# A change to a kernel

A Trainium2 kernel in Tile. Each change is traced through the code before it is run; then its result is given, and at the end why.

## The inputs

From the reference program:

~~~python
D_MODEL = 1024
BATCH = 1
SEQ = 1024
DEPTH = 1
D_MIX = D_MODEL
D_POOL = D_MIX // 2
POOL_WINDOWS = (2, 4, 8, 16)
N_POOL_GROUPS = len(POOL_WINDOWS)
POOL_GROUP = D_POOL // N_POOL_GROUPS
HEAD_DIM = 64
D_ATTN = D_MIX - D_POOL
N_HEADS = D_ATTN // HEAD_DIM
N_KV_HEADS = 2
GQA_GROUP = N_HEADS // N_KV_HEADS
D_KV = N_KV_HEADS * HEAD_DIM
WINDOW = 128
BLOCK = 128
IN_WIDTHS = (D_POOL, D_POOL, D_ATTN, D_KV, D_KV, D_ATTN)
D_IN = sum(IN_WIDTHS)
EPS = 1e-6
NEG_INF = -1e30
kernel_name = "hybrid_pool_swa_sink_parallel_heads"
_drawn_inputs = setup_inputs
def setup_inputs(seed: int = 0) -> dict:
    key = jax.random.key(seed)
    ks = jax.random.split(key, 9)
    x = jax.random.normal(ks[0], (BATCH, SEQ, D_MODEL), jnp.float32)
    w_in = jax.random.normal(ks[1], (DEPTH, D_MODEL, D_IN), jnp.float32) * D_MODEL ** -0.5
    pool_w = jax.random.normal(ks[2], (DEPTH, N_POOL_GROUPS, POOL_GROUP, POOL_GROUP), jnp.float32) * POOL_GROUP ** -0.5
    pool_scale = 1.0 + 0.1 * jax.random.normal(ks[3], (DEPTH, D_POOL), jnp.float32)
    attn_sinks = 0.5 * jax.random.normal(ks[4], (DEPTH, N_HEADS), jnp.float32)
    w_out = jax.random.normal(ks[5], (DEPTH, D_MIX, D_MODEL), jnp.float32) * D_MIX ** -0.5
    norm_pre = 1.0 + 0.1 * jax.random.normal(ks[6], (DEPTH, D_MODEL), jnp.float32)
    norm_post = 1.0 + 0.1 * jax.random.normal(ks[7], (DEPTH, D_MODEL), jnp.float32)
    return {"x": x, "w_in": w_in, "pool_w": pool_w, "pool_scale": pool_scale,
            "attn_sinks": attn_sinks, "w_out": w_out, "norm_pre": norm_pre, "norm_post": norm_post}
def setup_inputs(seed=0):
    import zlib
    import numpy as np
    out = dict(_drawn_inputs(seed))
    spreads = {}
    factors = {'attn_sinks': 5.971}
    for name, (base, spread) in spreads.items():
        noise = np.random.default_rng([zlib.crc32(name.encode()), seed]).standard_normal(out[name].shape)
        drawn = base * np.exp(spread * noise) if base else spread * noise
        out[name] = __import__('jax').numpy.asarray(drawn.astype(out[name].dtype))
    for name, factor in factors.items():
        out[name] = (out[name] * factor).astype(out[name].dtype)
    return out
~~~

## The kernel

This version passes the check below.

~~~python
from contextlib import ExitStack
import concourse.bass as bass
import concourse.tile as tile
from concourse import mybir
from concourse._compat import with_exitstack
from concourse.masks import make_identity
F16 = mybir.dt.float16
F32 = mybir.dt.float32
BF16 = mybir.dt.bfloat16
I32 = mybir.dt.int32
U16 = mybir.dt.uint16
AF = mybir.ActivationFunctionType
ALU = mybir.AluOpType
ENG = mybir.EngineType
AX = mybir.AxisListType
PSUM = bass.MemoryType.PSUM
P = 128
S = 1024
D = 1024
KT = D // P
NB = S // P
HD = 64
EPS = 1e-6
NEG = -1e30
WINDOWS = (2, 4, 8, 16)
PAD = 16
EXP_MASK = 0x7F800000
PASSES = ((0, 0), (0, 1), (1, 0))
@with_exitstack
def trunk(ctx: ExitStack, tc, x, w_in, pool_w, pool_scale, attn_sinks, w_out, norm_pre, norm_post, out):
    nc = tc.nc
    x = x[0]
    out = out[0]
    w_in = w_in[0].rearrange("(kt p) n -> p kt n", p=P)
    w_out = w_out[0]
    const = ctx.enter_context(tc.tile_pool(name="const", bufs=1))
    big = ctx.enter_context(tc.tile_pool(name="big", bufs=1))
    raw_pool = ctx.enter_context(tc.tile_pool(name="raw", bufs=4))
    hl_pool = ctx.enter_context(tc.tile_pool(name="hl", bufs=6))
    t4 = ctx.enter_context(tc.tile_pool(name="t4", bufs=8))
    t2 = ctx.enter_context(tc.tile_pool(name="t2", bufs=8))
    small = ctx.enter_context(tc.tile_pool(name="small", bufs=4))
    att = tc.alloc_tile_pool(name="att", bufs=1)
    ps_acc = ctx.enter_context(tc.tile_pool(name="ps_acc", bufs=2, space=PSUM))
    ps_b = ctx.enter_context(tc.tile_pool(name="ps_b", bufs=4, space=PSUM))
    ps_pv = ctx.enter_context(tc.tile_pool(name="ps_pv", bufs=1, space=PSUM))
    ps_sp = ctx.enter_context(tc.tile_pool(name="ps_sp", bufs=1, space=PSUM))
    def col(name, bufs=None):
        return small.tile([P, 1], F32, tag=name, name=name, bufs=bufs)
    def work(name):
        return t4.tile([P, S + 8], F32, tag="t4", name=name)[:, :S]
    def half_of(half):
        return slice(half * 512, (half + 1) * 512)
    def block_of(n):
        return slice(n * P, (n + 1) * P)
    def bank(name, n=512):
        return ps_b.tile([P, 512], F32, tag="b", name=name)[:, :n]
    def pow2_of(absmax, p, s, e):
        nc.vector.tensor_scalar(
            p.bitcast(I32), absmax.bitcast(I32), EXP_MASK, None, op0=ALU.bitwise_and
        )
        nc.vector.tensor_scalar(p, p, 2.0**-40, 2.0**-e, op0=ALU.max, op1=ALU.mult)
        nc.vector.reciprocal(s, p)
    def spread(m):
        t = ps_sp.tile([P, 512], F32, tag="sp", name="spread")[:, :P]
        nc.tensor.transpose(t, m.broadcast_to([P, P]), ident)
        return t
    def widest(t):
        a = col("amall")
        nc.vector.tensor_reduce(a, t, axis=AX.X, op=ALU.max)
        return a
    def abssum(src, junk, m):
        nc.scalar.activation(junk, src, AF.Abs, accum_out=m)
    def split(src, s, hi, lo, eng=nc.vector):
        nc.scalar.activation(hi, src, AF.Copy, scale=s)
        eng.scalar_tensor_tensor(lo, src, s, hi, op0=ALU.mult, op1=ALU.subtract)
    V, K = ("v", 0), ("k", 0)
    QS, PGS, US, AGS = ([(kind, c) for c in range(4)] for kind in ("q", "pg", "u", "ag"))
    order = [K] + QS + PGS + US + AGS
    first_slot = {}
    for group, s0 in (([K] + QS, 0), (PGS, 10), (US, 18), (AGS, 26)):
        for i, ch in enumerate(group):
            first_slot[ch] = s0 + i
    slots = []
    for group in ([K] + QS, PGS, US, AGS):
        slots += [(ch, half) for half in range(2) for ch in group]
    def cols_of(kind, c):
        if kind == "u":
            return [(c * P, P)]
        if kind == "pg":
            return [(512 + c * P, P)]
        if kind == "q":
            return [(1024 + c * HD, HD), (1024 + 256 + c * HD, HD)]
        if kind == "k":
            return [(1536, P)]
        if kind == "v":
            return [(1664, P)]
        return [(1792 + c * HD, HD), (1792 + 256 + c * HD, HD)]
    raws = {}
    def load_w(ch):
        t = raw_pool.tile([P, KT, P], F32, tag="raw", name="wraw")
        o = 0
        for c0, n in cols_of(*ch):
            nc.sync.dma_start(t[:, :, o : o + n], w_in[:, :, c0 : c0 + n])
            o += n
        raws[ch] = t
    x_tiles = {}
    def load_x(tt):
        t = work(f"x{tt}")
        nc.sync.dma_start(t, x[block_of(tt), :])
        x_tiles[tt] = t
    def load_wo(k):
        t = work("woraw")
        if k < 4:
            nc.sync.dma_start(t, w_out[block_of(k), :])
        else:
            for kv in range(2):
                r0 = 512 + (k - 4 + 4 * kv) * HD
                nc.sync.dma_start(t[kv * HD : (kv + 1) * HD, :], w_out[r0 : r0 + HD, :])
        return t
    grow = const.tile([P, D], F32, name="grow")
    pre = work("pre")[:1, :]
    ones = const.tile([1, P], F32, name="ones")
    nc.vector.memset(ones, 1.0)
    ident = const.tile([P, P], F32, name="ident")
    make_identity(nc, ident)
    mhalf = const.tile([P, 1], F32, name="mhalf")
    nc.gpsimd.memset(mhalf, -0.5)
    hT = big.tile([P, 2, KT, S], F16, name="hT")
    cat = big.tile([P, KT, S], F32, name="cat")
    qT = att.tile([P, 2, 4, S], F16, name="qT")
    kT = att.tile([P, 2, S], F16, name="kT")
    vst = att.tile([P, 2, NB, P], F16, name="vst")
    gsc = const.tile([P, 1], F32, name="gsc")
    gsq = const.tile([P, 1], F32, name="gsq")
    def gains():
        m = small.tile([1, 1], F32, tag="gm", name="gm")
        nc.vector.tensor_reduce(m, pre, axis=AX.X, op=ALU.max, apply_absolute_value=True)
        rows = [bank("gain") for _ in range(3)]
        most = rows[2][:, :1]
        for half in range(2):
            nc.tensor.matmul(rows[half], ones, pre[:, half_of(half)], start=True, stop=True)
        nc.tensor.matmul(most, ones, m, start=True, stop=True)
        nc.vector.tensor_copy(grow[:, half_of(0)], rows[0])
        nc.vector.tensor_copy(grow[:, half_of(1)], rows[1])
        nc.vector.tensor_scalar(
            gsc.bitcast(I32), most.bitcast(I32), EXP_MASK, None, op0=ALU.bitwise_and
        )
        nc.vector.tensor_scalar(gsc, gsc, 2.0**-40, 2.0**-8, op0=ALU.max, op1=ALU.mult)
        nc.vector.tensor_scalar(gsq, gsc, gsc, 1.0 / D, op0=ALU.mult, op1=ALU.mult)
    whl, wp, bounds, spreads = {}, {}, {}, {}
    def bound_w(ch):
        whl[ch] = hl_pool.tile([P, 2, KT, P], F16, tag="hl", name="whl")
        m = col("as", 6)
        abssum(raws[ch], whl[ch][:, 0].bitcast(BF16), m)
        bounds[ch] = m
    def spread_w(chs):
        m = bounds.pop(chs[0])
        for ch in chs[1:]:
            nc.vector.tensor_tensor(m, m, bounds.pop(ch), op=ALU.max)
        spreads[chs] = spread(m)
    wu = {}
    halves = {}
    def scale_w(chs):
        a = widest(spreads.pop(chs))
        p, s = col("wp", 8), col("ws", 6)
        pow2_of(a, p, s, 14)
        u = small.tile([P, 1], F32, tag="wu", name="wu", bufs=10)
        nc.vector.tensor_tensor(u, p, gsc, op=ALU.mult)
        for ch in chs:
            wu[ch] = u
            halves[ch] = s
    def high_w(ch):
        nc.scalar.activation(whl[ch][:, 0], raws[ch], AF.Copy, scale=halves[ch])
    def low_w(ch):
        w, s = whl[ch], halves.pop(ch)
        nc.vector.scalar_tensor_tensor(
            w[:, 1], raws.pop(ch), s, w[:, 0], op0=ALU.mult, op1=ALU.subtract
        )
    rstds, h_tiles, flips = {}, {}, {}
    def norm_scan(tt):
        junk = t2.tile([P, 1024], BF16, tag="t2", name="junk")
        ss = col("ss")
        nc.scalar.activation(junk, x_tiles[tt], AF.Square, accum_out=ss)
        ms = col("ms")
        nc.vector.tensor_scalar(ms, ss, D * EPS, gsq, op0=ALU.add, op1=ALU.mult)
        rstds[tt] = col("rstd")
        nc.gpsimd.tensor_tensor(rstds[tt], ms, mhalf, op=ALU.pow)
    def norm_scale(tt):
        h = h_tiles[tt] = work(f"h{tt}")
        nc.vector.scalar_tensor_tensor(
            h, x_tiles.pop(tt), rstds.pop(tt), grow, op0=ALU.mult, op1=ALU.mult
        )
    def flip(tt):
        h = h_tiles.pop(tt)
        flips[tt] = [bank("tp") for _ in range(2)]
        for b in range(2):
            for i in range(4):
                nc.tensor.transpose(flips[tt][b][:, block_of(i)], h[:, block_of(4 * b + i)], ident)
    def land_hi(tt):
        for b, tp in enumerate(flips[tt]):
            nc.scalar.copy(
                hT[:, 0, 4 * b : 4 * b + 4, block_of(tt)], tp.rearrange("p (i t) -> p i t", t=P)
            )
    def land_lo(tt):
        for b, tp in enumerate(flips.pop(tt)):
            ks = slice(4 * b, 4 * b + 4)
            nc.vector.tensor_tensor(
                hT[:, 1, ks, block_of(tt)], tp.rearrange("p (i t) -> p i t", t=P),
                hT[:, 0, ks, block_of(tt)], op=ALU.subtract,
            )
    DOWN = 2.0**-19
    def products(acc, pairs):
        for i, (a, b) in enumerate(pairs):
            nc.tensor.matmul(acc, a, b, start=i == 0, stop=i == len(pairs) - 1)
    def v_tile(tt):
        w = whl[V]
        pv = bank("pv", P)
        products(pv, [
            (hT[:, b, k, block_of(tt)], w[:, a, k, :]) for a, b in PASSES for k in range(KT)
        ])
        split(pv, DOWN, vst[:, 0, tt, :], vst[:, 1, tt, :])
    def proj(ch, half, middle=None, early=None):
        w = whl[ch]
        acc = ps_acc.tile([P, 512], F32, tag="acc", name="acc")
        for k in range(KT):
            if k == 1 and early:
                early()
            if k == 4 and middle:
                middle()
            for i, (a, b) in enumerate(PASSES):
                nc.tensor.matmul(
                    acc, w[:, a, k, :], hT[:, b, k, half_of(half)],
                    start=k == 0 and i == 0, stop=k == KT - 1 and i == 2,
                )
        return acc
    sinks = const.tile([P, 8], F32, name="sinks")
    pscale = const.tile([P, 4], F32, name="pscale")
    pw = const.tile([P, 4, P], F32, name="pw")
    bias = const.tile([P, 8, P], BF16, name="bias")
    bias0 = const.tile([P, 8, P], BF16, name="bias0")
    own_key = const.tile([P, 2, P], BF16, name="own_key")
    invc = const.tile([P, 16], F32, name="invc")
    vo = const.tile([P, 1], F32, name="vo")
    ku = const.tile([P, 1], F32, name="ku")
    qu = const.tile([P, 4], F32, name="qu")
    wom = const.tile([P, KT], F32, name="wom")
    wop = const.tile([P, 1], F32, name="wop")
    wos = const.tile([P, 1], F32, name="wos")
    def load_constants():
        nc.sync.dma_start(sinks, attn_sinks[0:1, :].partition_broadcast(P))
        nc.sync.dma_start(pscale, pool_scale[0].rearrange("(g p) -> p g", p=P))
        nc.sync.dma_start(pw, pool_w[0].rearrange("g c d -> c g d"))
    def constants():
        cnt = const.tile([P, 16], F32, name="cnt")
        nc.gpsimd.iota(
            cnt, [[1, 16]], base=1, channel_multiplier=0, allow_small_or_imprecise_dtypes=True
        )
        nc.vector.reciprocal(invc, cnt)
        nc.gpsimd.memset(own_key, 1.0)
        nc.gpsimd.affine_select(
            own_key, own_key, pattern=[[0, 2], [-1, P]], compare_op=ALU.is_ge, fill=0.0,
            base=0, channel_multiplier=1,
        )
        near, far = (work(n)[:, :P] for n in ("near", "far"))
        for t, base in ((near, 0), (far, P)):
            nc.gpsimd.iota(
                t, [[-1, P]], base=base, channel_multiplier=1,
                allow_small_or_imprecise_dtypes=True,
            )
        nc.vector.copy_predicated(far, own_key[:, 0, :].bitcast(U16), near)
        for h in range(8):
            nc.gpsimd.tensor_scalar(
                bias[:, h, :], far, -(2.0 ** -(h + 1)), 0.0, op0=ALU.mult, op1=ALU.add
            )
        nc.gpsimd.affine_select(
            bias0, bias, pattern=[[0, 8], [-1, P]], compare_op=ALU.is_ge, fill=NEG,
            base=0, channel_multiplier=1,
        )
    att_sc, att_s, att_p, att_f, att_r, att_o = {}, {}, {}, {}, {}, {}
    def score_mm(n):
        k0 = 0 if n else 1
        for pr in range(2):
            banks = [bank("sc").rearrange("p (c b s) -> p c b s", c=2, b=2) for _ in range(2)]
            for ci in range(2):
                for i, (a, b) in enumerate(PASSES):
                    for kv in range(2):
                        rows = slice(kv * HD, (kv + 1) * HD)
                        nc.tensor.matmul(
                            banks[kv][:, ci, k0:, :],
                            qT[rows, a, 2 * pr + ci, block_of(n)],
                            kT[rows, b, (n - 1 + k0) * P : (n + 1) * P],
                            start=i == 0, stop=i == 2,
                        )
            att_sc[n, pr] = banks
    def score_land(n):
        st = t4.tile([P, S + 8], F32, tag="t4", name="st").rearrange("p (h s) -> p h s", h=8)
        nc.vector.tensor_copy(st[:, :, P], sinks)
        for pr in range(2):
            for kv, sc in enumerate(att_sc.pop((n, pr))):
                hs = slice(4 * kv + 2 * pr, 4 * kv + 2 * pr + 2)
                if n:
                    nc.vector.copy_predicated(sc[:, :, 0, :], own_key.bitcast(U16), sc[:, :, 1, :])
                nc.vector.scalar_tensor_tensor(
                    st[:, hs, :P], sc[:, :, 0 if n else 1, :], qu[:, 2 * pr : 2 * pr + 1],
                    (bias if n else bias0)[:, hs, :], op0=ALU.mult, op1=ALU.add,
                )
        negm = small.tile([P, 8], F32, tag="negm", name="negm")
        nc.vector.tensor_reduce(negm, st, axis=AX.X, op=ALU.max, negate=True)
        att_s[n] = (st, negm)
    def exps(n):
        st, negm = att_s[n]
        sums = small.tile([P, 8], F32, tag="sums", name="sums")
        for h in range(8):
            nc.scalar.activation(
                st[:, h, :], st[:, h, :], AF.Exp, bias=negm[:, h : h + 1],
                accum_out=sums[:, h : h + 1],
            )
        att_s[n] = (st, sums)
    def turn(n):
        st, sums = att_s.pop(n)
        ph = att.tile([P, 2, 8, P], F16, tag="ph", name="ph")
        nc.scalar.activation(ph[:, 0], st[:, :, :P], AF.Copy, scale=4096.0)
        att_f[n] = (st, sums, ph)
    def turn_low(n):
        st, sums, ph = att_f[n]
        nc.vector.scalar_tensor_tensor(
            ph[:, 1], st[:, :, :P], 4096.0, ph[:, 0], op0=ALU.mult, op1=ALU.subtract
        )
        full = att.tile([P, 2, 8, P], F16, tag="full", name="full", bufs=2)
        nc.sync.dma_start_transpose(
            full.rearrange("p a j t -> p (a j) t"), ph.rearrange("p a j s -> p (a j s)")
        )
        nc.vector.reciprocal(sums, sums)
        r = t2.tile([P, 512], F32, tag="t2", name="r")
        nc.gpsimd.tensor_copy(
            r.rearrange("p (c kv d) -> p c kv d", c=4, kv=2),
            sums.rearrange("p (kv c) -> p c kv", kv=2).unsqueeze(3).broadcast_to([P, 4, 2, HD]),
        )
        att_f[n] = full
        att_r[n] = r
    def mask(n):
        full = att_f.pop(n)
        if n == 0:
            att_p[n] = [(0, full)]
            return
        own = att.tile([P, 2, 8, P], F16, tag="own", name="own")
        f, o = (t.rearrange("p a j t -> p (a j) t") for t in (full, own))
        nc.gpsimd.affine_select(
            o, f, pattern=[[0, 16], [1, P]], compare_op=ALU.is_ge, fill=0.0,
            base=0, channel_multiplier=-1,
        )
        nc.gpsimd.affine_select(
            f, f, pattern=[[0, 16], [-1, P]], compare_op=ALU.is_ge, fill=0.0,
            base=-1, channel_multiplier=1,
        )
        att_p[n] = [(n, own), (n - 1, full)]
    def divide(n):
        r = att_r.pop(n)
        rb = ps_pv.tile([P, 512], F32, tag="pv", name="rb")
        for c in range(4):
            nc.tensor.transpose(rb[:, block_of(c)], r[:, block_of(c)], ident)
        nc.scalar.activation(
            cat[:, 4:8, block_of(n)], rb.rearrange("p (c t) -> p c t", t=P), AF.Copy, scale=vo
        )
    def pv_mm(n):
        parts = att_p.pop(n)
        pv = ps_pv.tile([P, 512], F32, tag="pv", name="pvo")
        total = 3 * len(parts)
        i = 0
        for tt, t in parts:
            for a, b in PASSES:
                for kv in range(2):
                    nc.tensor.matmul(
                        pv[kv * HD : (kv + 1) * HD, :],
                        vst[:, a, tt, kv * HD : (kv + 1) * HD], t[:, b, 4 * kv : 4 * kv + 4, :],
                        start=i == 0, stop=i == total - 1,
                    )
                i += 1
        att_o[n] = pv
    def pv_land(n):
        dst, pv = cat[:, 4:8, block_of(n)], att_o.pop(n)
        nc.vector.tensor_tensor(dst, pv.rearrange("p (c t) -> p c t", t=P), dst, op=ALU.mult)
    tails = const.tile([P, 4, PAD], F32, name="tails")
    pool_in, pool_out, pool_acc = {}, {}, {}
    def strip(name):
        return t2.tile([P, PAD + 512], F32, tag="t2", name=name)
    def land_u(c, half, acc):
        ug = strip("ug")
        nc.scalar.activation(ug[:, PAD:], acc, AF.Copy, scale=wu["u", c])
        if half:
            nc.scalar.copy(ug[:, :PAD], tails[:, c, :])
        else:
            nc.vector.memset(ug[:, :PAD], 0.0)
            nc.scalar.activation(tails[:, c, :], acc[:, 512 - PAD :], AF.Copy, scale=wu["u", c])
        pool_in[c, half] = ug
    def pool_windows(c, half):
        ug = pool_in.pop((c, half))
        w = WINDOWS[c]
        cur, d = ug, 1
        while d < w:
            nxt = strip("win")
            lo = 2 * d - 1
            nc.vector.tensor_tensor(
                nxt[:, lo:], cur[:, lo:], cur[:, lo - d : PAD + 512 - d], op=ALU.add
            )
            cur = nxt
            d *= 2
        res = strip("res")[:, PAD:]
        nc.vector.scalar_tensor_tensor(
            res, cur[:, PAD:], 1.0 / w, ug[:, PAD:], op0=ALU.mult, op1=ALU.subtract
        )
        if half == 0:
            first = slice(PAD, PAD + w - 1)
            nc.vector.tensor_tensor(cur[:, first], cur[:, first], invc[:, : w - 1], op=ALU.mult)
            nc.vector.tensor_tensor(res[:, : w - 1], cur[:, first], ug[:, first], op=ALU.subtract)
        pool_out[c, half] = res
    def pool_mm(c, half):
        acc = pool_acc[c, half] = bank("mixed")
        nc.tensor.matmul(acc, pw[:, c, :], pool_out.pop((c, half)), start=True, stop=True)
    def pool_gate(c, half):
        acc = pool_acc.pop((c, half))
        gate = cat[:, c, half_of(half)]
        nc.vector.scalar_tensor_tensor(
            gate, acc, pscale[:, c : c + 1], gate, op0=ALU.mult, op1=ALU.mult
        )
    def land_slot(ch, half, acc):
        kind, c = ch
        hs = half_of(half)
        if kind == "k":
            split(acc, DOWN, kT[:, 0, hs], kT[:, 1, hs])
        elif kind == "q":
            split(acc, DOWN, qT[:, 0, c, hs], qT[:, 1, c, hs])
        elif kind == "pg":
            nc.scalar.activation(cat[:, c, hs], acc, AF.Copy, scale=wu[ch])
        elif kind == "u":
            land_u(c, half, acc)
        else:
            gt = t2.tile([P, 512], F32, tag="t2", name="gt")
            nc.scalar.activation(gt, acc, AF.Silu, scale=wu[ch])
            dst = cat[:, 4 + c, hs]
            nc.vector.tensor_tensor(dst, dst, gt, op=ALU.mult)
    def scale_qk():
        for i in range(0, 4, 2):
            nc.vector.scalar_tensor_tensor(
                qu[:, i : i + 1], wu["q", i], 2.0**35, wu[K], op0=ALU.mult, op1=ALU.mult
            )
    def scale_v():
        nc.vector.tensor_scalar(vo, wu[V], 2.0**7, None, op0=ALU.mult)
    wo_raw = {}
    def bound_wo(k):
        junk = t2.tile([P, 1024], BF16, tag="t2", name="junk")
        abssum(wo_raw.pop(("b", k)), junk, wom[:, k : k + 1])
    late = {}
    def open_late():
        att.release()
        lp = ctx.enter_context(tc.tile_pool(name="late", bufs=1, reuse_waits="tile"))
        late["wo"] = lp.tile([P, 2, KT, D], F16, name="wo")
        late["post"] = lp.tile([P, D], F32, name="post")
        nc.sync.dma_start(late["post"], norm_post[0:1, :].partition_broadcast(P))
    def split_wo(k):
        nc.scalar.activation(late["wo"][:, 0, k, :], wo_raw["o", k], AF.Copy, scale=wos)
    def low_wo(k):
        nc.vector.scalar_tensor_tensor(
            late["wo"][:, 1, k, :], wo_raw.pop(("o", k)), wos, late["wo"][:, 0, k, :],
            op0=ALU.mult, op1=ALU.subtract,
        )
    cats, residue = {}, {}
    cp = const.tile([P, NB], F32, name="cp")
    cs = const.tile([P, NB], F32, name="cs")
    eps_of = const.tile([P, NB], F32, name="eps_of")
    def bound_cat(n):
        cats[n] = hl_pool.tile([P, 2, KT, P], F16, tag="hl", name="chl")
        m = col("as", 6)
        abssum(cat[:, :, block_of(n)], cats[n][:, 0].bitcast(BF16), m)
        bounds["c", n] = m
    def scale_cat(n):
        a = widest(spreads.pop(("c", n)))
        p, s, eps = (t[:, n : n + 1] for t in (cp, cs, eps_of))
        pow2_of(a, p, s, 14)
        split(cat[:, :, block_of(n)], s, cats[n][:, 0], cats[n][:, 1])
        e = col("e")
        nc.vector.tensor_tensor(e, s, wos, op=ALU.mult)
        nc.vector.tensor_scalar(eps, e, e, EPS, op0=ALU.mult, op1=ALU.mult)
    def load_res(n):
        residue[n] = work(f"xr{n}")
        nc.sync.dma_start(residue[n], x[block_of(n), :])
    def out_mm(n, nh, hs=None):
        c, wo = cats[n], late["wo"]
        hs = hs or half_of(nh)
        if nh % 2 == 0:
            acc = ps_acc.tile([P, 512], F32, tag="acc", name="y")
        else:
            acc = bank("y")
        acc = acc[:, : hs.stop - hs.start]
        ks = [4, 5, 6, 7, 0, 1, 2, 3]
        products(acc, [
            (c[:, a, k, :], wo[:, b, k, hs]) for k in ks for a, b in PASSES
        ])
        junk = t2.tile([P, 512], BF16, tag="t2", name="junk")
        q = col("yss")
        nc.scalar.activation(junk[:, : hs.stop - hs.start], acc, AF.Square, accum_out=q)
        eps = eps_of[:, n : n + 1]
        nc.vector.scalar_tensor_tensor(eps, q, 1.0 / D, eps, op0=ALU.mult, op1=ALU.add)
        return acc
    def out_last(n):
        o, xr = work(f"o{n}"), residue.pop(n)
        for nh, hs in enumerate((slice(0, 512), slice(512, 896), slice(896, 1024))):
            acc = out_mm(n, nh, hs)
            nc.vector.tensor_tensor(o[:, hs], acc, late["post"][:, hs], op=ALU.mult)
        f = col("yf")
        nc.gpsimd.tensor_tensor(f, eps_of[:, n : n + 1], mhalf, op=ALU.pow)
        for nh in range(2):
            hs = half_of(nh)
            nc.vector.scalar_tensor_tensor(
                o[:, hs], o[:, hs], f, xr[:, hs], op0=ALU.mult, op1=ALU.add
            )
            nc.sync.dma_start(out[block_of(n), hs], o[:, hs])
    def out_store(n, accs):
        f = col("yf")
        nc.gpsimd.tensor_tensor(f, eps_of[:, n : n + 1], mhalf, op=ALU.pow)
        o = work(f"o{n}")
        xr = residue.pop(n)
        for nh, acc in enumerate(accs):
            hs = half_of(nh)
            nc.vector.scalar_tensor_tensor(
                o[:, hs], acc, f, late["post"][:, hs], op0=ALU.mult, op1=ALU.mult
            )
            nc.gpsimd.tensor_tensor(o[:, hs], o[:, hs], xr[:, hs], op=ALU.add)
            nc.sync.dma_start(out[block_of(n), hs], o[:, hs])
    with tc.manual_schedule(engines={ENG.PE, ENG.Activation, ENG.DVE, ENG.Pool, ENG.SP}):
        nc.scalar.dma_start(pre, norm_pre[0:1, :])
        load_x(0)
        load_x(1)
        load_w(K)
        load_x(2)
        load_x(3)
        load_w(V)
        load_w(QS[0])
        load_w(QS[1])
        load_x(4)
        load_x(5)
        accs = {0: ps_acc.tile([P, 512], F32, tag="acc", name="acc")}
        def part(tt):
            products(accs[0][:, block_of(tt)], [
                (whl[K][:, a, k, :], hT[:, b, k, block_of(tt)]) for a, b in PASSES for k in range(KT)
            ])
        def unit(s):
            ch, half = slots[s]
            accs[s] = proj(ch, half)
        def land_unit(s):
            land_slot(*slots[s], accs.pop(s))
        gains()
        norm_scan(0)
        norm_scale(0)
        flip(0)
        norm_scan(1)
        norm_scale(1)
        bound_w(K)
        spread_w((K,))
        flip(1)
        norm_scan(2)
        scale_w((K,))
        norm_scale(2)
        norm_scan(3)
        land_hi(0)
        high_w(K)
        land_lo(0)
        norm_scale(3)
        flip(2)
        low_w(K)
        load_w(QS[2])
        load_x(6)
        land_hi(1)
        bound_w(V)
        spread_w((V,))
        land_lo(1)
        flip(3)
        scale_w((V,))
        land_hi(2)
        land_lo(2)
        land_hi(3)
        high_w(V)
        part(0)
        land_lo(3)
        low_w(V)
        load_w(QS[3])
        load_x(7)
        bound_w(QS[0])
        bound_w(QS[1])
        for tt in range(1, 4):
            part(tt)
        spread_w((QS[0], QS[1]))
        norm_scan(4)
        land_unit(0)
        scale_w((QS[0], QS[1]))
        high_w(QS[0])
        high_w(QS[1])
        norm_scale(4)
        low_w(QS[0])
        low_w(QS[1])
        load_constants()
        v_tile(0)
        v_tile(1)
        norm_scan(5)
        v_tile(2)
        v_tile(3)
        bound_w(QS[2])
        norm_scale(5)
        unit(1)
        bound_w(QS[3])
        norm_scan(6)
        spread_w((QS[2], QS[3]))
        flip(4)
        flip(5)
        norm_scan(7)
        norm_scale(6)
        land_hi(4)
        land_hi(5)
        scale_w((QS[2], QS[3]))
        land_lo(4)
        high_w(QS[2])
        high_w(QS[3])
        unit(2)
        land_lo(5)
        norm_scale(7)
        land_unit(1)
        low_w(QS[2])
        low_w(QS[3])
        flip(6)
        flip(7)
        land_hi(6)
        land_lo(6)
        unit(3)
        land_hi(7)
        land_lo(7)
        land_unit(2)
        v_tile(4)
        v_tile(5)
        constants()
        unit(4)
        land_unit(3)
        v_tile(6)
        v_tile(7)
        land_unit(4)
        scale_v()
        scale_qk()
        loads = iter(PGS + US + AGS)
        def load_next():
            ch = next(loads, None)
            if ch:
                load_w(ch)
        for _ in range(4):
            load_next()
        LATE = 20
        wo_hi = wo_lo = 0
        state = {"wo": False}
        last = len(slots)
        for s in range(5, last):
            ch, half = slots[s]
            n, odd = (s - 5) // 2, (s - 5) % 2
            if not odd:
                if 2 <= n <= NB + 1:
                    pv_land(n - 2)
                if 1 <= n <= NB:
                    mask(n - 1)
                if n < NB:
                    score_mm(n)
            elif n < NB:
                turn(n)
            if 20 <= s < 24:
                gate = cat[:, s - 20, :]
                nc.scalar.activation(gate, gate, AF.Silu)
            gates = list(pool_out)
            def sums():
                for key in list(pool_in):
                    pool_windows(*key)
            def lows():
                for c2 in list(halves):
                    low_w(c2)
                    load_next()
            def scales():
                for key in list(bounds):
                    if key[0] in ("wo", "c"):
                        spreads[key] = spread(bounds.pop(key))
                        if key[0] == "c":
                            scale_cat(key[1])
                        else:
                            pow2_of(widest(spreads.pop(key)), wop, wos, 14)
                            state["wo"] = True
                    elif first_slot[key] == s + 3:
                        spread_w((key,))
                        scale_w((key,))
                        high_w(key)
            def middle():
                if s < LATE:
                    scales()
                if not odd and 1 <= n <= NB:
                    divide(n - 1)
                for key in gates:
                    pool_mm(*key)
            ready = list(halves)
            if s < LATE:
                sums()
                lows()
                acc = proj(ch, half, middle)
            else:
                acc = proj(ch, half, middle, scales)
                sums()
                for c2 in ready:
                    low_w(c2)
                    load_next()
                if s >= 26 and wo_lo < wo_hi:
                    low_wo(wo_lo)
                    wo_lo += 1
            if odd and 1 <= n <= NB:
                pv_mm(n - 1)
            if odd and n < NB:
                turn_low(n)
            for c2 in order:
                if first_slot[c2] == s + 5:
                    bound_w(c2)
            if 9 <= s < 9 + KT:
                wo_raw["b", s - 9] = load_wo(s - 9)
            if 11 <= s < 11 + KT:
                bound_wo(s - 11)
            if s == 11 + KT:
                m = bounds["wo", 0] = col("wom")
                nc.vector.tensor_reduce(m, wom, axis=AX.X, op=ALU.max)
            if s >= 30:
                bound_cat(s - 30)
            if not odd and n < NB:
                score_land(n)
            for key in gates:
                pool_gate(*key)
            land_slot(ch, half, acc)
            if s >= 23 and wo_hi < KT:
                split_wo(wo_hi)
                wo_hi += 1
            if not odd and n < NB:
                exps(n)
            if s == 5 + 2 * NB + 1:
                open_late()
            if 21 <= s < 21 + KT:
                wo_raw["o", s - 21] = load_wo(s - 21)
            if s >= last - 2:
                load_res(s - last + 2)
        for n in range(NB):
            if n + 2 < NB:
                load_res(n + 2)
            if n + 4 < NB:
                bound_cat(n + 4)
            if n == NB - 1:
                out_last(n)
                break
            accs = []
            for nh in range(2):
                accs.append(out_mm(n, nh))
                for key in list(bounds)[:1]:
                    spreads[key] = spread(bounds.pop(key))
                    scale_cat(key[1])
            out_store(n, accs)
_INS = ["x", "w_in", "pool_w", "pool_scale", "attn_sinks", "w_out", "norm_pre", "norm_post"]
_OUTS = [((1, 1024, 1024), "float32")]
def kernel(**inputs):
    import numpy as _np
    import concourse.bacc as _bacc
    import concourse.tile as _tile
    from concourse import mybir as _mybir
    from concourse.bass_utils import run_bass_kernel_spmd as _run
    nc = _bacc.Bacc("TRN2", target_bir_lowering=False, num_devices=1)
    arrays, args = {}, []
    for name in _INS:
        a = _np.ascontiguousarray(inputs[name])
        arrays[f"in_{name}_dram"] = a
        args.append(
            nc.dram_tensor(
                f"in_{name}_dram", a.shape, _mybir.dt.from_np(a.dtype), kind="ExternalInput"
            ).ap()
        )
    for i, (shape, dtype) in enumerate(_OUTS):
        dt = _mybir.dt.from_np(_np.dtype(dtype))
        args.append(nc.dram_tensor(f"out_{i}_dram", shape, dt, kind="ExternalOutput").ap())
    with _tile.TileContext(nc, schedule_with_timeline_sim=True) as tc:
        trunk(tc, *args)
    r = _run(nc, [arrays], core_ids=[0])
    got = tuple(r.results[0][f"out_{i}_dram"] for i in range(len(_OUTS)))
    return got[0]
~~~

## The check

Each version is built for the chip and then run in the instruction-level simulator with its race detector on. The run must end, and the outputs must be finite and agree with the reference within bounds. A version can fail by a data race, a semaphore race, a deadlock, NaN or inf, wrong values, a read of memory that it has not written, or a refusal by the build. The simulator fills memory that was never written with NaN and refuses most reads of bytes that still belong to an earlier tile. Tile gives a tile its slot at its first write; tiles of one tag take their slots in the order in which the code first writes them, while other ready work may be reordered; a deadlock over slots is found when the kernel is built. The race detector takes semaphore waits and drains, with what follows from them, as order. Queue order serves between TensorE's matmuls and transposes, except in the row-tile case below; on another engine it does not order a compute instruction's write after an earlier compute instruction's read, whatever the distance. It also counts as data races, when nothing orders them, two engines on one PSUM bank and 32-partition quadrant, reads included; two matmuls from different row tiles of one tiling mode into one bank and quadrant; and two Pool instructions in which different Q7 cores both read or both write the same 16 partitions, the cores being counted from each operand's start partition. A wait on an engine's compute instruction covers its earlier compute instructions. Most reads of SBUF or PSUM bytes last written under another tensor's name are refused, padding included.

## Change 1, to the kernel above

~~~diff
--- before.py
+++ after.py
@@ -320,25 +320,25 @@
     def turn(n):
         st, sums = att_s.pop(n)
         ph = att.tile([P, 2, 8, P], F16, tag="ph", name="ph")
-        nc.scalar.activation(ph[:, 0], st[:, :, :P], AF.Copy, scale=4096.0)
+        nc.vector.tensor_scalar(sums, sums, 2.0**-12, None, op0=ALU.mult)
+        nc.vector.reciprocal(sums, sums)
+        for h in range(8):
+            nc.scalar.activation(
+                ph[:, 0, h], st[:, h, :P], AF.Copy, scale=sums[:, h : h + 1]
+            )
         att_f[n] = (st, sums, ph)
     def turn_low(n):
         st, sums, ph = att_f[n]
-        nc.vector.scalar_tensor_tensor(
-            ph[:, 1], st[:, :, :P], 4096.0, ph[:, 0], op0=ALU.mult, op1=ALU.subtract
-        )
+        for h in range(8):
+            nc.vector.scalar_tensor_tensor(
+                ph[:, 1, h], st[:, h, :P], sums[:, h : h + 1], ph[:, 0, h],
+                op0=ALU.mult, op1=ALU.subtract,
+            )
         full = att.tile([P, 2, 8, P], F16, tag="full", name="full", bufs=2)
         nc.sync.dma_start_transpose(
             full.rearrange("p a j t -> p (a j) t"), ph.rearrange("p a j s -> p (a j s)")
         )
-        nc.vector.reciprocal(sums, sums)
-        r = t2.tile([P, 512], F32, tag="t2", name="r")
-        nc.gpsimd.tensor_copy(
-            r.rearrange("p (c kv d) -> p c kv d", c=4, kv=2),
-            sums.rearrange("p (kv c) -> p c kv", kv=2).unsqueeze(3).broadcast_to([P, 4, 2, HD]),
-        )
         att_f[n] = full
-        att_r[n] = r
     def mask(n):
         full = att_f.pop(n)
         if n == 0:
@@ -355,14 +355,6 @@
             base=-1, channel_multiplier=1,
         )
         att_p[n] = [(n, own), (n - 1, full)]
-    def divide(n):
-        r = att_r.pop(n)
-        rb = ps_pv.tile([P, 512], F32, tag="pv", name="rb")
-        for c in range(4):
-            nc.tensor.transpose(rb[:, block_of(c)], r[:, block_of(c)], ident)
-        nc.scalar.activation(
-            cat[:, 4:8, block_of(n)], rb.rearrange("p (c t) -> p c t", t=P), AF.Copy, scale=vo
-        )
     def pv_mm(n):
         parts = att_p.pop(n)
         pv = ps_pv.tile([P, 512], F32, tag="pv", name="pvo")
@@ -379,8 +371,10 @@
                 i += 1
         att_o[n] = pv
     def pv_land(n):
-        dst, pv = cat[:, 4:8, block_of(n)], att_o.pop(n)
-        nc.vector.tensor_tensor(dst, pv.rearrange("p (c t) -> p c t", t=P), dst, op=ALU.mult)
+        nc.scalar.activation(
+            cat[:, 4:8, block_of(n)], att_o.pop(n).rearrange("p (c t) -> p c t", t=P),
+            AF.Copy, scale=vo,
+        )
     tails = const.tile([P, 4, PAD], F32, name="tails")
     pool_in, pool_out, pool_acc = {}, {}, {}
     def strip(name):
@@ -653,6 +647,7 @@
         for _ in range(4):
             load_next()
         LATE = 20
+        WO = 17
         wo_hi = wo_lo = 0
         state = {"wo": False}
         last = len(slots)
@@ -666,8 +661,6 @@
                     mask(n - 1)
                 if n < NB:
                     score_mm(n)
-            elif n < NB:
-                turn(n)
             if 20 <= s < 24:
                 gate = cat[:, s - 20, :]
                 nc.scalar.activation(gate, gate, AF.Silu)
@@ -695,14 +688,16 @@
             def middle():
                 if s < LATE:
                     scales()
-                if not odd and 1 <= n <= NB:
-                    divide(n - 1)
                 for key in gates:
                     pool_mm(*key)
             ready = list(halves)
+            if odd and n < NB and s >= LATE:
+                turn(n)
             if s < LATE:
                 sums()
                 lows()
+                if odd and n < NB:
+                    turn(n)
                 acc = proj(ch, half, middle)
             else:
                 acc = proj(ch, half, middle, scales)
@@ -710,9 +705,10 @@
                 for c2 in ready:
                     low_w(c2)
                     load_next()
-                if s >= 26 and wo_lo < wo_hi:
-                    low_wo(wo_lo)
-                    wo_lo += 1
+                for _ in range(2 if s >= 31 else 1):
+                    if wo_lo < wo_hi:
+                        low_wo(wo_lo)
+                        wo_lo += 1
             if odd and 1 <= n <= NB:
                 pv_mm(n - 1)
             if odd and n < NB:
@@ -720,11 +716,11 @@
             for c2 in order:
                 if first_slot[c2] == s + 5:
                     bound_w(c2)
-            if 9 <= s < 9 + KT:
-                wo_raw["b", s - 9] = load_wo(s - 9)
-            if 11 <= s < 11 + KT:
-                bound_wo(s - 11)
-            if s == 11 + KT:
+            if WO - 2 <= s < WO - 2 + KT:
+                wo_raw["b", s - WO + 2] = load_wo(s - WO + 2)
+            if WO <= s < WO + KT:
+                bound_wo(s - WO)
+            if s == WO + KT - 1:
                 m = bounds["wo", 0] = col("wom")
                 nc.vector.tensor_reduce(m, wom, axis=AX.X, op=ALU.max)
             if s >= 30:
@@ -734,15 +730,15 @@
             for key in gates:
                 pool_gate(*key)
             land_slot(ch, half, acc)
-            if s >= 23 and wo_hi < KT:
+            if s >= 26 and wo_hi < KT:
                 split_wo(wo_hi)
                 wo_hi += 1
             if not odd and n < NB:
                 exps(n)
             if s == 5 + 2 * NB + 1:
                 open_late()
-            if 21 <= s < 21 + KT:
-                wo_raw["o", s - 21] = load_wo(s - 21)
+            if WO + KT - 1 <= s < WO + 2 * KT - 1:
+                wo_raw["o", s - WO - KT + 1] = load_wo(s - WO - KT + 1)
             if s >= last - 2:
                 load_res(s - last + 2)
         for n in range(NB):
~~~

### Trace

1. The hunks in order.
- `turn`: `sums` (tag "sums", [128,8]) is multiplied by 2^-12 and inverted on VectorE. Eight ScalarE copies write `ph[:, 0, h]` with a per-head scale.
- `turn_low`: eight VectorE ops write `ph[:, 1, h]`. The reciprocal, `r` (t2) and its Pool copy go.
- `divide` goes, and with it the "rb" use of `ps_pv` and the first write of `cat[:, 4:8]`.
- `pv_land`: one ScalarE copy, PSUM to `cat[:, 4:8]`, scale `vo`.
- `WO = 17` is new.
- `turn(n)` moves to just before `proj`; the `divide` call goes.
- `low_wo`: the gate `s >= 26` goes; up to two calls from s = 31.
- `load_wo` "b", `bound_wo` and the `wom` reduce move to s = 15..22, 17..24 and 24.
- `split_wo` starts at s = 26 instead of 23.
- The "o" loads move from 21..28 to 24..31.

2. Does the new scaling keep the value? `exps` accumulates `sums[:, h]` over `st[:, h, :]`, which is 129 columns with the sink in column 128. After `tensor_scalar` and `reciprocal`, `sums` holds 4096/sum. Then `ph[:, 0, h]` is exp × 4096/sum, at most 4096, inside fp16. Before, `ph` held 4096 × exp and `cat` got pv × (vo/sum). Now `cat` gets pv × vo with 1/sum already inside `ph`. `vo` is `wu[V]` × 2^7, and 2^12 × 2^-19 × 2^7 = 1. The low half uses the same `sums` and the same high half, so the two agree.

3. Are the operands legal? `sums[:, h : h + 1]` is [128,1] fp32 in SBUF, allowed as an ACTIVATE scale and as a VectorE pointer scalar. All SBUF inputs start at partition 0. `pv_land` reads PSUM on ScalarE, which has a read port there. Does the in-place `sums` chain followed by a scalar read risk the stale read of which the Trainium skill warns in its VectorE text? Tile derives semaphores from the tile accesses on both engines; `sums` is a plain pool tile, so the dependency is visible.

4. `ps_pv`, one slot. pv_mm(0) is at n = 1 odd, s = 8; pv_land(0) at n = 2 even, s = 9; pv_mm(1) at s = 10. At the end, pv_mm(7) is at s = 22 and pv_land(7) at n = 9, s = 23. Each writer follows the previous reader in code, so no slot cycle arises. `cat[:, 4:8]` is now first written by `pv_land`, last at s = 23; the "ag" landing `dst * gt` starts at s = 26. The Silu at s = 20..23 touches channels 0..3 only. No reader precedes the writer.

5. `turn` placement. Odd n < 8 gives s = 6, 8, .., 20. For s = 6..18, `turn` follows `lows()`; at s = 20 (n = 7) it runs before `proj`. exps(n) ran at s - 1, so `att_s[n]` exists. turn_low(n) follows in the same s. `ph` has one slot; the transpose of n - 1 was emitted two slots earlier. `full` (bufs 2) keeps its pattern.

6. Bound of w_out. bound_wo(k) runs at s = 17 + k, after its load at s = 15 + k. At s = 24 bound_wo(7) is emitted, then the reduce of `wom` over eight written columns. scales() at s = 25 computes `wop` and `wos`. The first `split_wo`, at s = 26, reads `wos`, already written. `scale_cat` first needs `wos` after s = 30. This closes.

7. t4 and t2 slots. "b" raws live from 15 + k to 17 + k, about three at once; `st` adds one or two. "o" raws live from 24 + k to about 27 + k, about four. Eight slots suffice, with `xr` at 32 and 33. In t2, `bound_wo` junk at 17..24 now meets the window strips of "u" (s = 19..26): at most four wins, `res`, junk and `ug` per slot. The previous `res` is read by `pool_mm` in `proj` before `sums()` for s >= 20. No tile's last reader comes after a write that needs its slot.

8. Is each `low_wo` issued? `slots` holds 10 + 8 + 8 + 8 = 34 entries, so s ends at 33. `split_wo` comes late in the body, `low_wo` earlier in the same body.
- s = 26: wo_hi = 0, so no low; then split 0, wo_hi = 1.
- s = 27: low 0; split 1.
- s = 28, 29, 30: low 1, 2, 3; splits 2, 3, 4, so wo_hi = 5.
- s = 31: two tries; wo_lo 4 < 5 gives low 4, then 5 < 5 fails; split 5.
- s = 32: low 5; 6 < 6 fails; split 6, wo_hi = 7.
- s = 33: low 6; 7 < 7 fails; split 7, wo_hi = 8.
The loop ends with wo_lo = 7. The second try never fires, because splits advance one a slot and lows are already one behind. Before the change, splits ran at 23..30 and lows at 26..33, eight of each.

9. Does anything later write low 7? The final `for n in range(NB)` calls `load_res`, `bound_cat`, `out_mm`, `spread`, `scale_cat`, `out_store` and `out_last`; none calls `low_wo`. So `late["wo"][:, 1, 7, :]` is never written. The `wo` tile is a fresh one from pool "late", opened after `att.release()`, with no memset.

10. Is it read? `out_mm` uses `wo[:, b, k, hs]` for k in [4, 5, 6, 7, 0, ..] and PASSES (0,0), (0,1), (1,0). At k = 7 the pass (0,1) reads `wo[:, 1, 7, hs]`, in `out_mm(0, 0)` already. Those bytes were either left to an `att` tile or never written. The build has no cause to stop: the tile has its slot from split_wo(0), and the matmul operands are legal.

11. Ranking. Scaling, PSUM reuse, slot order and `wos` close. The missing eighth low half is certain on every schedule, and the read itself is met before any NaN would reach an output. The forecast is a read of memory that was never written or still carries an earlier tile's data, at the first output block.

Verdict before the run: it reads memory that it has not written, or goes out of bounds (chance of passing: 3 in 100).

### Result

The version read memory that it had not written, or went out of bounds.

~~~text
RuntimeError: Attempt to read data for sbuf tensor wo_2299 (id: 264) accessed memory that's potentially conflicting with
  - full_1988 (line 337, id: 222)
~~~

## Trying a fix

Steps 8 to 10 found it: `wo_2299` is `late["wo"]`, whose low part 7 is never written, so `out_mm` meets bytes of `full_1988` from released `att`. The repair must supply `low_wo(7)`; splitting from s = 25 restores eight lows in the loop.

~~~diff
--- before.py
+++ after.py
@@ -731,5 +731,5 @@
                 pool_gate(*key)
             land_slot(ch, half, acc)
-            if s >= 26 and wo_hi < KT:
+            if s >= 25 and wo_hi < KT:
                 split_wo(wo_hi)
                 wo_hi += 1
~~~

Splits run at s = 25 to 32 and lows at 26 to 33, eight each. The first split follows `load_wo(0)` at 24 and `scales()` inside `proj` at 25, which writes `wos`; each later raw is loaded one slot before its split. The raws are released no later, so t4 pressure does not grow. What remains is a fault in the attention rewrite that the early stop hid, a race or wrong values; none is visible in its arithmetic. Chance of passing: 92 in 100.

The patched version passed the check.

The run confirms the missing eighth low half and that no second fault lay behind it in the check; the patched version was not run on a chip. The patch cures the fault and keeps the rest of the change, giving up one slot of the delay of `split_wo`. The second `low_wo` try from s = 31 still never fires. By the counts, a call of `low_wo(7)` between the two loops would also write the missing slice and keep `s >= 26` (not run).

## Why change 1 failed

Every slice that a matmul reads must have been written under its own tensor's name. Here only `low_wo` writes the low halves of `late["wo"]`, at most one call per trip (two from s = 31), and only for splits that an earlier trip made. With the splits at s = 26..33 the eighth split came in the last trip, after that trip's `low_wo` tries, and the output loop has no `low_wo`.

Before the change the splits ran at s = 23..30 and the lows at 26..33, so the last split came three trips before the last low and all eight were made.

A chip would be harmed: the code multiplies stale bytes into every output block (not run).

The trace in hindsight. The forecast was right. Step 8 decided it by running `wo_lo` and `wo_hi` from s = 26 to 33, and its counts hold; steps 9 and 10, which found no later writer and named the reader, hold too. Step 10 left open whether the bytes were an `att` tile's or never written; the message settles it as `full`, an `att` tile. Step 7's "Eight slots suffice" rests on approximate counts and its closing claim on readers is not enumerated, but the failing version was built and ran as far as the refused read, so its slots did not deadlock. The patched version passed with the rescaled `ph`, the single `ps_pv` slot, the moved `turn` and the load lines unaltered, which settles those points for the check.

To carry over. When a change delays the first of two paired per-slot steps in a loop of fixed length, count the second step's calls to the last trip, with their order inside the body, and confirm that every slice read afterwards was written.
